# A change to a kernel

A Trainium2 kernel in raw Bass. Each change is traced through the code before it is run; then its result is given, and at the end why.

## The inputs

From the reference program:

~~~python
D_MODEL = 1024
BATCH = 1
SEQ = 2048
DEPTH = 1
CHUNK = 64
CONV_WIDTH = 3
D_CONV = D_MODEL
HEAD_DIM = 64
N_HEADS = D_MODEL // HEAD_DIM
D_RWKV = N_HEADS * HEAD_DIM
DECAY_RANK = 64
AAA_RANK = 64
VMIX_RANK = 32
GATE_RANK = 128
N_EXPERTS = 32
N_GROUPS = 8
EXPERTS_PER_GROUP = N_EXPERTS // N_GROUPS
TOP_K = 2
D_EXPERT = 512
M_BLK = 128
NORM_EPS = 1e-6
LN_X_EPS = 64e-5
N_PLAIN = 3 * D_CONV + 2 * D_MODEL
N_SHIFT = 3 * D_RWKV + DECAY_RANK + AAA_RANK + GATE_RANK
N_IN = N_PLAIN + N_SHIFT
kernel_name = 'hybrid_conv_rwkv7_grouped_moe_trunk'
_drawn_inputs = setup_inputs
def setup_inputs(seed: int = 0) -> dict:
    key = jax.random.key(seed)
    ks = jax.random.split(key, 32)
    f32 = jnp.float32
    nrm = lambda k, shape, scale: jax.random.normal(k, shape, f32) * scale
    inv = lambda n: float(n) ** -0.5
    return {
        'x': nrm(ks[0], (BATCH, SEQ, D_MODEL), 1.0),
        'c': nrm(ks[1], (BATCH, D_MODEL), 1.0),
        'w_ada': nrm(ks[2], (DEPTH, D_MODEL, 6 * D_MODEL), 0.5 * inv(D_MODEL)),
        'b_ada': nrm(ks[3], (DEPTH, 6 * D_MODEL), 0.01),
        'norm1_gain': 1.0 + nrm(ks[4], (DEPTH, D_MODEL), 0.05),
        'norm2_gain': 1.0 + nrm(ks[5], (DEPTH, D_MODEL), 0.05),
        'w_in': nrm(ks[6], (DEPTH, D_MODEL, N_IN), inv(D_MODEL)),
        'token_mu': jax.random.uniform(ks[7], (DEPTH, N_SHIFT), f32),
        'conv_w': nrm(ks[8], (DEPTH, CONV_WIDTH, D_CONV), inv(CONV_WIDTH)),
        'w0': jnp.linspace(-6.0, -1.0, D_RWKV, dtype=f32)[None, :] + nrm(ks[9], (DEPTH, D_RWKV), 0.1),
        'decay_up': nrm(ks[10], (DEPTH, DECAY_RANK, D_RWKV), 0.1 * inv(DECAY_RANK)),
        'a0': nrm(ks[11], (DEPTH, D_RWKV), 0.1),
        'aaa_up': nrm(ks[12], (DEPTH, AAA_RANK, D_RWKV), 0.5 * inv(AAA_RANK)),
        'gate_up': nrm(ks[13], (DEPTH, GATE_RANK, D_RWKV), inv(GATE_RANK)),
        'k_k': 0.85 + nrm(ks[14], (DEPTH, D_RWKV), 0.05),
        'k_a': 1.0 + nrm(ks[15], (DEPTH, D_RWKV), 0.05),
        'r_k': nrm(ks[16], (DEPTH, N_HEADS, HEAD_DIM), 0.1),
        'ln_x_w': 1.0 + nrm(ks[17], (DEPTH, D_RWKV), 0.05),
        'ln_x_b': nrm(ks[18], (DEPTH, D_RWKV), 0.01),
        'vmix_down': nrm(ks[19], (DEPTH - 1, D_MODEL, VMIX_RANK), inv(D_MODEL)),
        'vmix_up': nrm(ks[20], (DEPTH - 1, VMIX_RANK, D_RWKV), inv(VMIX_RANK)),
        'v0': nrm(ks[21], (DEPTH - 1, D_RWKV), 0.1),
        'w_out': nrm(ks[22], (DEPTH, D_MODEL, D_MODEL), inv(D_MODEL)),
        'w_router': nrm(ks[23], (D_MODEL, N_EXPERTS), inv(D_MODEL)),
        'router_bias': nrm(ks[24], (N_EXPERTS,), 0.01),
        'w_expert_in': nrm(ks[25], (DEPTH, N_EXPERTS, D_MODEL, 2 * D_EXPERT), inv(D_MODEL)),
        'w_expert_out': nrm(ks[26], (DEPTH, N_EXPERTS, D_EXPERT, D_MODEL), inv(D_EXPERT)),
        'final_gain': 1.0 + nrm(ks[27], (D_MODEL,), 0.05),
    }
def setup_inputs(seed=0):
    import zlib
    import numpy as np
    out = dict(_drawn_inputs(seed))
    spreads = {}
    factors = {'decay_up': 8.0,
     'a0': 4.535,
     'k_k': 4.097,
     'k_a': 3.375,
     'ln_x_w': 3.959,
     'ln_x_b': 34.188}
    for name, (base, spread) in spreads.items():
        noise = np.random.default_rng([zlib.crc32(name.encode()), seed]).standard_normal(out[name].shape)
        drawn = base * np.exp(spread * noise) if base else spread * noise
        out[name] = __import__('jax').numpy.asarray(drawn.astype(out[name].dtype))
    for name, factor in factors.items():
        out[name] = (out[name] * factor).astype(out[name].dtype)
    return out
~~~

## The kernel

This version passes the check below. Parts that the changes do not touch are left out, as marked.

~~~python
import math
from contextlib import ExitStack
import concourse.bass as bass
from concourse import mybir
F32 = mybir.dt.float32
I32 = mybir.dt.int32
U32 = mybir.dt.uint32
ALU = mybir.AluOpType
ACT = mybir.ActivationFunctionType
AX = mybir.AxisListType
ds = bass.ds
P = 128
D = 1024
KT = D // P
T = 2048
G = 512
NG = T // G
C = 64
NC = G // C
STEPS = KT * NG
NTILE = T // P
# ... lines 22 to 28 left out
NBLK = (T * 2 + NE * (P - 1)) // P
EPS = 1e-6
LNX_EPS = 64e-5
DECAY_SCALE = -math.exp(-0.5)
TINY_SHIFT = 2.0 ** 30
N_PLAIN = 5 * D
RANK_COL = N_PLAIN + 3 * D
COLS = [("k", N_PLAIN + D), ("r", N_PLAIN), ("v", N_PLAIN + 2 * D), ("ch", 2 * D), ("cc", D), ("cb", 0),
        ("ga", 3 * D), ("gb", 4 * D)]
(Q_MUR, Q_MUK, Q_MUV, Q_KK, Q_KA, Q_A0, Q_W0, Q_RK, Q_LNW, Q_LNB, Q_CW0, Q_CW1, Q_CW2, Q_N1, Q_OMR, Q_OMK,
# ... lines 39 to 61 stand in the diff
ON_DVE = [u for u in PLAN if u[0] != "TR"]
def build(nc, io, out):
    ctx = ExitStack()
    with ctx:
        names = """consts_ready c_sig cond_ready par_rows par_T par_ready ada_done ada_row ada_T ada_col
        mod_ready xn_ready rw_in parq_step rank_done rank_carry rank_scaled rank_mixed rank_out rank_saved
        cleared ups_in gate_in wa_in gd_in par_step zdec_done zaaa_done cum_done norm_done center_done
        var_done gup_done bonus_done proj_done sg_ready a_ready carry_saved ksq_ready norm_max rk_ready
        rkbd_ready kk_ready b_ready ch_copied u_carry u_made cb_gated x_done u_done s_done y_done x_copied
        x_begun x_ahead yT_summed Q_near u_copied S_updated S_init yT_copied merged_ready merged_out gram_done
        gram_evac T_seeded Q_half Q_seeded tok_copied wo_in bcast_rows mix_done mixed x1_ready xn2_ready
        logit_done logit_copied aff_ready rank_mm hot_ready idx_mm idx_ready dest_ready blk_ready gu_done
        sig_ready silu_ready act_ready actT_done actT_ready y2_done y_dve y12 x2_ready o_ready shift_scaled
        shifted operands gates branch km_step rn_step P_step hats rs_step yc_step post_step conv_step sumsq
        ln_done rstd tr_done T_act T_dve index_col chain patterns ada_trip pair_go""".split()
        S = {n: ctx.enter_context(nc.semaphore(n)) for n in names}
# ... lines 78 to 86 left out
        def dram(name, shape, dt=F32):
            return nc.dram_tensor(name, shape, dt, kind="Internal").ap()
        rank_s = dram("rank_s", [2, P, T])
        merged_s = dram("merged_s", [D, T])
        x1_s = dram("x1_s", [T, D])
        xn2_s = dram("xn2_s", [T, D])
# ... lines 93 to 96 left out
        PJ = banks[0:2]
        M0, M1 = banks[2], banks[3]
        SA, SB, SC, SD = DUO[0][:, 1, :], DUO[1][:, 0, :], DUO[1][:, 1, :], DUO[0][:, 0, :]
# ... lines 100 to 120 left out
        hT = sb(main, "hT", [P, KT, T])
# ... lines 122 to 160 left out
        AR = [sb(p4, f"AR{x}", [P, NC, 2 * HD]) for x in range(2)]
        LTb = [sb(p4, f"LTb{x}", [P, NC, 2 * HD]) for x in range(2)]
        GKb = [sb(p4, f"GKb{x}", [P, NC, 2 * HD]) for x in range(2)]
        Tm = sb(p4, "Tm", [P, NC, HD])
        Qm = [sb(p4, f"Qm{x}", [P, NC, HD]) for x in range(2)]
        Zm = sb(p4, "Zm", [P, NC, HD])
        Bb = sb(p4, "Bb", [P, NC, HD])
        Kb = sb(p4, "Kb", [P, NC, HD])
        tok = [sb(p4, f"tok{x}", [P, 3, NC, HD]) for x in range(2)]
# ... lines 170 to 173 left out
        Pb = sb(p4, "Pb", [P, NC, C + 1])
# ... lines 175 to 193 left out
        pcs = [sb(p4, f"pcs{x}", [P, NC]) for x in range(2)]
# ... lines 195 to 275 left out
        def last(i):
            return isinstance(i, int)
# ... lines 278 to 294 left out
        def new8(n):
            return isinstance(n, int) and n < NF
# ... lines 297 to 299 left out
        NDV, NTK = len(ON_DVE), len(ON_ACT)
        def wait_gram(eng, i, u):
            eng.wait_ge(S["gram_done"], i * NUSE + use_at[u] + 1)
        def wait_evac(eng, i, u):
            if u in evac_at:
                eng.wait_ge(S["gram_evac"], i * NDV + evac_at[u] + 1)
            else:
                eng.wait_ge(S["tok_copied"], i * NTK + tok_at[u] + 1)
        def bank(u):
            return PAIRS[pair_of(u)][u[2]]
        def first(i):
            return isinstance(i, int) and i == 0
# ... lines 312 to 316 left out
        XB, YB = PJ, (M0, M1)
        X_LAST, Y_LAST = (SD, SA), (SB, SC)
        def prior(i):
            return None if isinstance(i, int) and i == 0 else i - 1
        def prior2(i):
            return None if isinstance(i, int) and i < 2 else i - 2
# ... lines 323 to 325 left out
        def _(sp):
# ... lines 327 to 387 left out
            def load_step(ct, g, final=False):
# ... lines 389 to 396 left out
                if turn:
                    for j in range(6):
                        sp.wait_ge(S["proj_done"], i * 8 + j + 1)
                        load_col(j, ct + 1)
                if prior2(i) is not None:
# ... lines 402 to 409 left out
                if turn:
                    for j in (6, 7):
                        sp.wait_ge(S["proj_done"], i * 8 + j + 1)
# ... lines 413 to 420 left out
            sp.wait_ge(S["proj_done"], 8 * STEPS)
# ... lines 422 to 427 left out
            def load5(n, s):
                if not (isinstance(n, int) and n < 2):
# ... lines 430 to 476 left out
            def load_expert(n, s, stored=None):
# ... lines 478 to 481 left out
                if stored is not None:
# ... lines 483 to 522 left out
        def _(pool):
# ... lines 524 to 535 left out
            def over8(m):
                return m.unsqueeze(1).to_broadcast([P, NC, HD])
            def hat(i, p, M, n):
                pool.wait_ge(S["operands"], i * 5 + 2)
                pool.wait_ge(S["operands"], i * 5 + n)
                nc.gpsimd.tensor_tensor(M[:, :, :], M[:, :, :],
                                        pcs[p][:, :].unsqueeze(2).to_broadcast([P, NC, HD]), ALU.mult)\
                    .then_inc(S["hats"], 1)
            def seeds(i, p):
                wait_evac(pool, i, ("L", 0, 1, 0))
                nc.gpsimd.tensor_tensor(Tm[:, :, :], Tm[:, :, :], over8(idents[:, :]), ALU.add).then_inc(S["T_seeded"], 1)
                wait_evac(pool, i, ("LT", 0, 0, 0))
# ... lines 548 to 557 left out
                wait_gram(pool, i, ("GK", 0, 1, 0))
# ... lines 559 to 586 left out
            def gather(n, s):
                if not (isinstance(n, int) and n < 2):
# ... lines 589 to 620 left out
        def _(pe):
# ... lines 622 to 689 left out
            def zdec(i):
                pe.wait_ge(S["wa_in"], i * 16 + 16)
                pe.wait_ge(S["ups_in"], tile_no(i) * 32 + 32)
                if not first(i):
                    pe.wait_ge(S["tok_copied"], i * NTK)
# ... lines 695 to 698 left out
            def norm(i):
                pe.wait_ge(S["ksq_ready"], i + 1)
                pe.wait_ge(S["a_ready"], i + 1)
                if prior2(i) is not None:
                    pe.wait_ge(S["yT_summed"], i - 1)
# ... lines 704 to 706 left out
            def gup(i):
                pe.wait_ge(S["gd_in"], i * 16 + 16)
                pe.wait_ge(S["gate_in"], tile_no(i) * 16 + 16)
                if prior2(i) is None:
# ... lines 711 to 714 left out
            def bonus(i):
                pe.wait_ge(S["rk_ready"], i + 1)
                pe.wait_ge(S["rkbd_ready"], i + 1)
                if prior2(i) is None:
                    pe.wait_ge(S["norm_max"], i + 1)
                else:
                    pe.wait_ge(S["rs_step"], i * 2 - 3)
                mm(M0[:, :], rkbd[:, :], rk[:, :], start=True, stop=True).then_inc(S["bonus_done"], 1)
            def centred(q, bk=M1):
                pe.wait_ge(S["yT_summed"], q + 1)
                mm(bk[:, :], center[:, :], yT[:, :], start=True, stop=True).then_inc(S["center_done"], 1)
            def variance(q, bk=M0):
                pe.wait_ge(S["yc_step"], q * 2 + 2)
                mm(bk[:, :], ones_bd[:, :], sq[:, :], start=True, stop=True).then_inc(S["var_done"], 1)
            released = [(S["shifted"], 3, 1), (S["shifted"], 3, 2), (S["shifted"], 3, 3), (S["ch_copied"], 1, 1), (S["u_made"], 1, 1),
                        (S["cb_gated"], 1, 1), (S["gates"], 2, 1), (S["gates"], 2, 2)]
# ... lines 731 to 757 stand in the diff
                mm(xb[a][HALF[h], 2 * HD:3 * HD], GKb[p][HALF[a], 4 * h + k, HD:2 * HD], tok[p][HALF[a], 0, 2 * k + h, :],
                   start=True, stop=True).then_inc(S["x_begun"], 1)
            def seq_x(q, c, p, xb=XB):
                if c == 0:
                    pe.wait_ge(S["S_init"], q + 1)
                else:
                    pe.wait_ge(S["S_updated"], q * NC + c)
                    pe.wait_ge(S["u_copied"], q * NC + c)
                pe.sem_inc(S["pair_go"])
                k, a = divmod(c, 2)
                mm(xb[a][HALF[a], 0:HD], GKb[p][HALF[a], 4 * a + k, HD:2 * HD], tok[p][HALF[a], 0, 2 * k + a, :],
                   start=True, stop=False)
                for h in (1 - a, a):
                    ins = mm(xb[h][HALF[h], 0:HD], AR[p][HALF[h], c, HD:2 * HD], St[HALF[h], c % 2, :],
                             start=h != a, stop=True)
                ins.then_inc(S["x_done"], 1)
            def seq_u(q, c, p, xb=XB):
                pe.wait_ge(S["x_copied"], q * NC + c + 1)
                pe.wait_ge(S["x_ahead"], q * NC + c + 1)
                pe.sem_inc(S["pair_go"])
                ha, h = HALF[c % 2], 1 - c % 2
                mm(xb[h][ha, 0:HD], Qm[p][HALF[h], slot_of(c), :], xsb[HALF[h], :], start=True, stop=False)
                for h in range(2):
                    ins = mm(xb[h][ha, 0:HD], Qm[p][HALF[h], slot_of(c), :], xs[HALF[h], :], start=h == c % 2, stop=True)
                ins.then_inc(S["u_done"], 1)
            def seq_sy(q, c, p, xb=XB, yb=YB):
                pe.wait_ge(S["u_copied"], q * NC + c + 1)
                if c:
                    pe.wait_ge(S["S_updated"], q * NC + c)
                elif not (isinstance(q, int) and q == STEPS - 1):
                    pe.wait_ge(S["branch"], q * 3 + 6)
                pe.sem_inc(S["pair_go"])
                k, a = divmod(c, 2)
                ha, cs = HALF[a], slice(c * C, c * C + C)
                for h in range(2):
                    mm(xb[a][HALF[h], HD:2 * HD], tok[p][ha, 2, 2 * k + h, :], tok[p][ha, 0, 2 * k + h, :],
                       start=True, stop=False)
                for h in range(2):
                    ins = mm(xb[a][HALF[h], HD:2 * HD], tok[p][ha, 1, 2 * k + h, :], ut[ha, h, :],
                             start=False, stop=True)
                ins.then_inc(S["s_done"], 1)
                for h in range(2):
                    mm(yb[a][HALF[h], cs], tok[p][ha, 0, 2 * k + h, :], GKb[p][ha, 4 * h + k, 0:HD],
                       start=True, stop=False)
                for h in range(2):
                    mm(yb[a][HALF[h], cs], ut[ha, h, :], LTb[p][ha, 4 * h + k, 0:HD], start=False, stop=h != a)
                for h in range(2):
# ... lines 805 to 811 stand in the diff
                    return [("LT", 0, b, 0)] if lv == 1 else [("T", lv - 1, b, 0)]
                if kind == "T":
                    return [("Z", lv, b, 0)] + ([("Q", lv - 1, b, 0)] if lv > 1 else [])
                if kind == "Q":
                    return [("Z", lv, b, 0)] + ([("Q", lv - 1, b, 0)] if lv > 1 else [])
                return []
            TILES = ((0, 0), (1, 1), (0, 1), (1, 0))
            def turned(kind, lv, p):
                k = lv % 2 * 2
                for b in range(2):
                    cs = slice(2 * (k + b), 2 * (k + b) + 2)
                    rows = (vt[:, P * (k + b):P * (k + b) + P], Bb[:, cs, :].rearrange("p c t -> p (c t)"),
                            Kb[:, cs, :].rearrange("p c t -> p (c t)"))[lv // 2]
                    tr(bank((kind, lv, b, 0))[:, 0:P], rows, ident[:, :]).then_inc(S["gram_done"], 1)
            def four_tiles(kind, lv, turns, p):
                bks = [bank((kind, lv, b, 0)) for b in range(2)]
                for k in range(2 * turns[0], 2 * turns[-1] + 2):
                    for n, (r, o) in enumerate(TILES):
                        rows, half = HALF[r], HALF[o]
                        a, h = (r, o) if kind == "Z" else (o, r)
                        c, e = 2 * k + a, 4 * h + k
                        one, two = bks[r][half, k * HD:k * HD + HD], bks[r][half, k * P:k * P + P]
                        if kind == "L":
                            ins = mm(one, AR[p][rows, c, HD:2 * HD], Bb[rows, c, :], start=True, stop=True)
                        elif kind == "LT":
                            ins = mm(two, Bb[rows, c, :], AR[p][rows, c, :], start=True, stop=True)
                        elif kind == "GK":
                            ins = mm(two, Kb[rows, c, :], AR[p][rows, c, :], start=True, stop=True)
                        elif kind == "Z":
# ... lines 841 to 845 left out
            def two_tiles(lv, p):
                bks = [bank(("Q", lv, b, 0)) for b in range(2)]
# ... lines 848 to 855 left out
            def product(i, p, kind, lv, turns):
                if 0 in turns:
                    reads = [r for b in range(2) for r in operands_of(kind, lv, b)]
                    held = [u for u in PLAN[:use_at[kind, lv, 0, 0]] if pair_of(u) == pair_of((kind, lv))]
                    reads += held[-2:]
                    if kind == "L" and not first(i):
                        pe.wait_ge(S["gram_evac"], i * NDV)
# ... lines 863 to 866 left out
                    if (kind, lv) == ("Z", 1):
                        pe.wait_ge(S["T_seeded"], i + 1)
                    if (kind, lv) == ("T", 1):
                        pe.wait_ge(S["Q_seeded"], i + 1)
                    if kind == "GK":
                        pe.wait_ge(S["operands"], i * 5 + 5)
                    if kind == "TR":
                        pe.wait_ge((S["shifted"], S["hats"], S["hats"])[lv // 2],
                                   (i * 3 + 3, i * 2 + 1, i * 2 + 2)[lv // 2])
                    pe.sem_inc(S["pair_go"])
                if kind == "TR":
                    turned(kind, lv, p)
                elif kind == "Q":
                    two_tiles(lv, p)
                else:
                    four_tiles(kind, lv, turns, p)
            def inverse_and_recurrence(i, p):
                q = prior(i)
                if q is not None:
                    seq_ahead(q, 0, 1 - p)
                pe.wait_ge(S["operands"], i * 5 + 4)
                for what, name, *more in SCHED:
                    if what == "use":
# ... lines 890 to 900 stand in the diff
                proj(i, 4)
            def tail(i, p):
                q = prior2(i)
                if q is not None:
                    pe.wait_ge(S["P_step"], i * 2 + 2)
                    centred(q)
                proj(i, 5)
                if q is not None:
                    variance(q)
                proj(i, 6)
                gup(i)
                proj(i, 7)
# ... lines 913 to 930 stand in the diff
                    pe.wait_ge(SL["mT_in"][s], uses(n) * 16)
                    if not (isinstance(n, int) and n < 2):
                        pe.wait_ge(S["mixed"], n - 1)
                ins = mm(banks[2 * s + j][:, :], mT[:, s, k, :], wo[:, k, j * 512:j * 512 + 512],
# ... lines 935 to 965 stand in the diff
                    out_mm(n, s, j, k)
            def xn_T(n, s):
                pe.wait_ge(S["xn2_ready"], n + 1)
                for half in range(2):
                    if not first(n):
                        pe.wait_ge((S["T_act"], S["T_dve"])[half], NTILE + n)
                    for k in range(4):
                        kk_ = 4 * half + k
                        ins = tr((SA, SB)[half][:, k * P:k * P + P], xn2[:, s, kk_ * P:kk_ * P + P], ident[:, :])
# ... lines 975 to 985 left out
            pe.wait_ge(S["rs_step"], STEPS * 2 - 1)
# ... lines 987 to 1071 left out
        def _(act):
# ... lines 1073 to 1123 left out
            def copy_begun(q, c, xb=XB):
                act.wait_ge(S["x_begun"], q * NC + c + 1)
                hp = HALF[1 - c % 2]
                fn(xsb[hp, :], xb[c % 2][hp, 2 * HD:3 * HD], ACT.Copy, scale=-1.0).then_inc(S["x_ahead"], 1)
            def copy_x(q, c, xb=XB):
                act.wait_ge(S["x_done"], q * NC + c + 1)
                for hp, bk in zip(HALF, xb):
                    ins = fn(xs[hp, :], bk[hp, 0:HD], ACT.Copy, scale=-1.0)
                ins.then_inc(S["x_copied"], 1)
            def copy_u(q, c, xb=XB):
                act.wait_ge(S["u_done"], q * NC + c + 1)
                ha = HALF[c % 2]
                for h in range(2):
                    ins = fn(ut[ha, h, :], xb[h][ha, 0:HD], ACT.Copy)
                ins.then_inc(S["u_copied"], 1)
            def copy_y(q, yb=YB):
                act.wait_ge(S["y_done"], q * NC + NC)
                if not first(q):
                    act.wait_ge(S["merged_ready"], q)
                for hp, bk in zip(HALF, yb):
                    ins = fn(yT[hp, :], bk[hp, :], ACT.Copy)
                ins.then_inc(S["yT_copied"], 1)
# ... lines 1146 to 1149 left out
            def rstd(q, bk=M0):
                act.wait_ge(S["var_done"], q + 1)
                fn(rs[:, :], bk[:, :], ACT.Ln, scale=1.0 / HD, bias=epsc[:, 1:2]).then_inc(S["rs_step"], 1)
                act.wait_ge(S["rs_step"], q * 2 + 1)
                fn(rs[:, :], rs[:, :], ACT.Exp, scale=-0.5).then_inc(S["rs_step"], 1)
            def step(i, p):
                q, q2 = prior(i), prior2(i)
                act.wait_ge(S["par_step"], i + 1)
                if not first(i):
                    act.wait_ge(S["shifted"], i * 3)
                fn(T3[:, :, 0:1], T3[:, :, G:G + 1], ACT.Copy, scale=nz[:, ds(group(i), 1)]).then_inc(S["carry_saved"], 1)
                act.wait_ge(S["carry_saved"], i + 1)
                def scaled(m, q_mu):
                    act.wait_ge(S["proj_done"], i * 8 + m + 1)
                    fn(T3[:, m, 1:G + 1], PJ[m % 2][:, :], ACT.Copy, scale=par[:, q_mu:q_mu + 1])\
                        .then_inc(S["shift_scaled"], 1)
                act.wait_ge(S["zdec_done"], i + 1)
                fn(sg[:, :], SB[:, :], ACT.Sigmoid, bias=par[:, Q_W0:Q_W0 + 1]).then_inc(S["sg_ready"], 1)
                act.wait_ge(S["zaaa_done"], i + 1)
# ... lines 1169 to 1180 stand in the diff
                    act.wait_ge(S["operands"], i * 5 - 2)
                    act.wait_ge(S["operands"], i * 5 - 3)
                fn(Pb[:, :, 1:C + 1], Pinv[:, :].rearrange("p (c t) -> p c t", t=C), ACT.Exp, scale=DECAY_SCALE)\
                    .then_inc(S["P_step"], 1)
                act.wait_ge(S["P_step"], i * 2 + 1)
                fn(Pinv[:, :], Pinv[:, :], ACT.Exp, scale=-DECAY_SCALE).then_inc(S["P_step"], 1)
                act.wait_ge(S["norm_max"], i + 1)
                fn(rn[:, :], rn[:, :], ACT.Ln, scale=TINY_SHIFT).then_inc(S["rn_step"], 1)
                act.wait_ge(S["rn_step"], i * 2 + 1)
                fn(rn[:, :], rn[:, :], ACT.Exp, scale=-0.5, bias=epsc[:, 2:3]).then_inc(S["rn_step"], 1)
                act.wait_ge(S["proj_done"], i * 8 + 4)
                fn(chs[:, :], PJ[1][:, :], ACT.Copy).then_inc(S["ch_copied"], 1)
                if q2 is not None:
                    centre(q2)
                    rstd(q2)
                act.wait_ge(S["proj_done"], i * 8 + 7)
                act.wait_ge(S["u_made"], i + 1)
                fn(chs[:, :], PJ[0][:, :], ACT.Sigmoid).then_inc(S["gates"], 1)
                act.wait_ge(S["proj_done"], i * 8 + 8)
                if q2 is not None:
                    act.wait_ge(S["post_step"], q2 * 4 + 4)
                fn(gg[p][:, :], PJ[1][:, :], ACT.Sigmoid).then_inc(S["gates"], 1)
                def copy_tok(m):
                    u = ("TR", m, 1, 0)
                    k = m % 2 * 2
                    wait_gram(act, i, u)
                    fn(tok[p][:, m // 2, 2 * k:2 * k + 4, :].rearrange("p (b h) t -> p b (h t)", b=2),
                       DUO[pair_of(u)][:, :, 0:P], ACT.Copy).then_inc(S["tok_copied"], 2)
                turned = None
                if q is not None:
# ... lines 1211 to 1217 stand in the diff
                        if name == "u":
                            copy_u(q, more[0])
                    if turned is not None:
                        copy_tok(turned)
# ... lines 1222 to 1242 stand in the diff
            centre(STEPS - 1, SA)
            rstd(STEPS - 1, SB)
            def norm2(n, s):
                act.wait_ge(S["x1_ready"], n + 1)
                if not first(n):
                    act.wait_ge(S["sumsq"], NTILE + n)
                fn(sq5[:, :], x1t[:, s], ACT.Square, accum_out=st5[:, s, 0:1]).then_inc(S["sumsq"], 1)
                act.wait_ge(S["sumsq"], NTILE + n + 1)
                fn(st5[:, s, 1:2], st5[:, s, 0:1], ACT.Ln, scale=1.0 / D, bias=epsc[:, 0:1]).then_inc(S["ln_done"], 1)
# ... lines 1252 to 1271 left out
            def xT_half(n, s):
                act.wait_ge(S["tr_done"], 4 * NTILE + n * 2 + 1)
                if not (isinstance(n, int) and n < 2):
# ... lines 1275 to 1282 left out
            def actT(n, s):
                act.wait_ge(S["actT_done"], n + 1)
                if not (isinstance(n, int) and n < 2):
# ... lines 1286 to 1317 left out
        def _(dve):
# ... lines 1319 to 1335 left out
            for lv in range(7):
                link(V.tensor_scalar(geq[:, lv, :], lx[:, :], float(2 ** lv), None, ALU.is_ge))
            for j, v in enumerate((1.0, 2.0, 64.0)):
                link(V.tensor_scalar(gequ[:, j, :], ux[:, :], v, None, ALU.is_ge))
            for lv in range(1, 6):
                link(V.tensor_tensor(mlev[:, lv - 1, :], geq[:, lv, :], geq[:, lv + 1, :], ALU.subtract))
# ... lines 1342 to 1447 left out
            def S_update(q, c, p, xb=XB):
                dve.wait_ge(S["s_done"], q * NC + c + 1)
                if c:
                    dve.wait_ge(S["S_updated"], q * NC + c)
                V.scalar_tensor_tensor(out=St[:, (c + 1) % 2, :], in0=St[:, c % 2, :], scalar=pcs[p][:, c:c + 1],
                                       in1=xb[c % 2][:, HD:2 * HD], op0=ALU.mult, op1=ALU.add)\
                    .then_inc(S["S_updated"], 1)
            def y_sum(q, yb=YB):
                dve.wait_ge(S["yT_copied"], q + 1)
                for h in range(2):
                    other = by_half(yT[HALF[h], :])[:, 1 - h]
                    ins = V.tensor_tensor(other, other, by_half(yb[1 - h][HALF[h], :])[:, 1 - h], ALU.add)
                ins.then_inc(S["yT_summed"], 1)
            def post(q, p, ks=range(5)):
                if 0 in ks:
                    dve.wait_ge(S["rs_step"], q * 2 + 2)
                    dve.wait_ge(S["yc_step"], q * 2 + 1)
                    V.tensor_tensor(yc[:, :], yc[:, :], rs[:, :], ALU.mult).then_inc(S["post_step"], 1)
                if 1 in ks:
                    dve.wait_ge(S["post_step"], q * 4 + 1)
                    V.tensor_scalar(yc[:, :], yc[:, :], parQ[:, Q_LNW:Q_LNW + 1], parQ[:, Q_LNB:Q_LNB + 1],
                                    ALU.mult, ALU.add).then_inc(S["post_step"], 1)
                if 2 in ks:
                    dve.wait_ge(S["post_step"], q * 4 + 2)
                    V.tensor_tensor(yc[:, :], yc[:, :], bv[p][:, :], ALU.add).then_inc(S["post_step"], 1)
                if 3 in ks:
                    dve.wait_ge(S["post_step"], q * 4 + 3)
                    V.tensor_tensor(yc[:, :], yc[:, :], gg[p][:, :], ALU.mult).then_inc(S["post_step"], 1)
                if 4 in ks:
                    dve.wait_ge(S["post_step"], q * 4 + 4)
                    if not first(q):
                        dve.wait_ge(S["merged_out"], q * 16)
                    V.tensor_tensor(mg[:, :], yc[:, :], conv[p][:, :], ALU.add).then_inc(S["merged_ready"], 1)
            def mixed(i, m, t, q_om):
                dve.wait_ge(S["shift_scaled"], i * 3 + m + 1)
                if m == 2 and not first(i):
                    wait_gram(dve, i - 1, ("TR", 1, 1, 0))
                V.scalar_tensor_tensor(out=t[:, :], in0=PJ[m % 2][:, :], scalar=par[:, q_om:q_om + 1],
                                       in1=T3[:, m, 0:G], op0=ALU.mult, op1=ALU.add).then_inc(S["shifted"], 1)
            def start_seq(q):
                if not first(q):
                    dve.wait_ge(S["S_updated"], q * NC)
# ... lines 1490 to 1492 left out
            def step(i, p):
                q, q2 = prior(i), prior2(i)
                if q is not None:
                    dve.wait_ge(S["par_step"], i)
                    dve.wait_ge(S["gates"], i * 2)
                if q2 is not None:
                    V.tensor_copy(parQ[:, :], PT[:, :, ds(q2 // NG, 1)].rearrange("p a b -> p (a b)"))\
                        .then_inc(S["parq_step"], 1)
                    dve.wait_ge(S["parq_step"], i - 1)
                V.tensor_copy(par[:, :], PT[:, :, ds(i // NG, 1)].rearrange("p a b -> p (a b)"))\
                    .then_inc(S["par_step"], 1)
                dve.wait_ge(S["par_step"], i + 1)
                if not first(i):
# ... lines 1506 to 1511 stand in the diff
                    dve.wait_ge(S["operands"], i * 5)
                V.tensor_tensor_scan(out=Pinv[:, :], data0=run[:, :], data1=sg[:, :], initial=0.0,
                                     op0=ALU.mult, op1=ALU.add).then_inc(S["cum_done"], 1)
                dve.wait_ge(S["a_ready"], i + 1)
                V.tensor_scalar(km[:, :], at[:, :], par[:, Q_KA:Q_KA + 1], par[:, Q_OKA:Q_OKA + 1],
                                ALU.mult, ALU.add).then_inc(S["km_step"], 1)
# ... lines 1518 to 1528 stand in the diff
                dve.wait_ge(S["rn_step"], i * 2 + 2)
                V.scalar_tensor_tensor(out=kk[:, :], in0=kt[:, :], scalar=par[:, Q_KK:Q_KK + 1], in1=rn[:, :],
                                       op0=ALU.mult, op1=ALU.mult).then_inc(S["kk_ready"], 1)
                if q2 is not None:
                    dve.wait_ge(S["y_done"], i * NC - NC)
                    dve.wait_ge(S["S_updated"], i * NC - NC)
                if q is not None:
                    start_seq(q)
                dve.wait_ge(S["P_step"], i * 2 + 1)
# ... lines 1538 to 1555 left out
                dve.wait_ge(S["proj_done"], i * 8 + 5)
# ... lines 1557 to 1566 left out
                dve.wait_ge(S["proj_done"], i * 8 + 6)
                V.tensor_tensor(cg[:, :], PJ[1][:, :], cg[:, :], ALU.mult).then_inc(S["cb_gated"], 1)
                if q2 is not None:
                    post(q2, p)
# ... lines 1571 to 1581 left out
                def evacuate(kind, lv, b):
                    u = (kind, lv, b, 0)
                    wait_gram(dve, i, u)
                    V.tensor_tensor((LTb if kind == "LT" else GKb)[p][:, 4 * b:4 * b + 4, :],
                                    bank(u)[:, :].rearrange("p (c t) -> p c t", t=P),
                                    over(mN[:, :], 4), ALU.mult).then_inc(S["gram_evac"], 1)
                def evacuate_both(kind, lv):
                    u = (kind, lv, 1, 0)
                    wait_gram(dve, i, u)
                    bk = DUO[pair_of(u)][:, :, 0:4 * HD].rearrange("p b (c t) -> p b c t", t=HD)
                    to = {"L": Tm, "Z": Zm, "T": Tm, "Q": Qm[p]}[kind][:, :, :].rearrange("p (b c) t -> p b c t", b=2)
                    if kind in ("L", "Z"):
                        mask = m0s[:, :] if kind == "L" else mlevs[:, lv - 1, :]
# ... lines 1595 to 1598 left out
                    ins.then_inc(S["gram_evac"], 2)
                def half_seeds():
                    dve.wait_ge(S["gram_evac"], i * NDV + evac_at["LT", 0, 1, 0] + 1)
# ... lines 1602 to 1605 left out
                def hop(name, c):
                    if q is not None and name == "sy":
                        S_update(q, c, 1 - p)
                done = None
                for n, (what, name, *more) in enumerate(SCHED):
                    if what == "use" and name != "TR" and 1 in more[1]:
                        if name not in ("LT", "GK"):
                            evacuate_both(name, more[0])
                        else:
                            evacuate(name, more[0], 0)
                            if SCHED[n + 1][0] == "hop":
                                hop(*SCHED[n + 1][1:])
                                done = n + 1
                            evacuate(name, more[0], 1)
                            if name == "LT":
# ... lines 1621 to 1640 stand in the diff
                dve.wait_ge(S["mix_done"], n + 1)
                if not (isinstance(n, int) and n < 2):
                    dve.wait_ge(SL["x1_out"][s], (n // 2) * 16)
                    dve.wait_ge(S["sumsq"], NTILE + n - 1)
                    dve.wait_ge(S["xn2_ready"], n - 1)
                for j in range(2):
                    ins = V.tensor_tensor(x1t[:, s, 512 * j:512 * j + 512], banks[2 * s + j][:, :],
                                          g1b[:, 512 * j:512 * j + 512], ALU.mult)
                ins.then_inc(S["mixed"], 1)
                dve.wait_ge(S["mixed"], n + 1)
                dve.wait_ge(SL["x5_in"][s], uses(n) * 16)
                V.tensor_tensor(x1t[:, s], x1t[:, s], x5[:, s], ALU.add).then_inc(S["x1_ready"], 1)
            def scale5(n, s):
                dve.wait_ge(S["rstd"], NTILE + n + 1)
                if not (isinstance(n, int) and n < 2):
# ... lines 1656 to 1665 left out
            post(STEPS - 1, 1)
# ... lines 1667 to 1766 left out
            def xT_half(n, s):
                dve.wait_ge(S["tr_done"], 4 * NTILE + n * 2 + 2)
                if not (isinstance(n, int) and n < 2):
# ... lines 1770 to 1774 left out
            def swiglu(n, s):
# ... lines 1776 to 1778 left out
                if not (isinstance(n, int) and n < 2):
                    dve.wait_ge(S["actT_done"], n - 1)
                V.tensor_tensor(actb[:, s], banks[1][:, :], gsig[:, s], ALU.mult).then_inc(S["act_ready"], 1)
            def y_half(n, s):
                dve.wait_ge(S["y2_done"], n + 1)
                if not (isinstance(n, int) and n < 2):
# ... lines 1785 to 1833 left out
def kernel(**inputs):
# ... lines 1835 to 1840 left out
    for name in _INS:
        a = _np.ascontiguousarray(inputs[name])
        arrays[f"in_{name}_dram"] = a
        io[name] = nc.dram_tensor(f"in_{name}_dram", a.shape, _mybir.dt.from_np(a.dtype), kind="ExternalInput").ap()
    out = nc.dram_tensor("out_0_dram", (1, T, D), F32, kind="ExternalOutput").ap()
# ... lines 1846 to 1848 left out
~~~

## The check

Each version is built for the chip and then run in the instruction-level simulator with its race detector on. The run must end, and the outputs must be finite and agree with the reference within bounds. A version can fail by a data race, a semaphore race, a deadlock, NaN or inf, wrong values, a read of memory that it has not written, or a refusal by the build. The simulator fills memory that was never written with NaN and refuses most reads of bytes that still belong to an earlier tile.

## Change 1, to the kernel above

~~~diff
--- before.py
+++ after.py
@@ -39,23 +39,20 @@
  Q_OMV, Q_OKA) = range(18)
 NLOAD = 14
 NQ = 18
-def level(lv, hops):
-    return [("Z", lv, (0, 1)), hops[0], ("TR", lv - 1, (0, 1)), hops[1], ("T", lv, (0, 1)), hops[2],
-            ("Q", lv, (0, 1)), hops[3]]
+HALF_NC = NC // 2
 def sched_plan():
-    n = [(kind, c) for c in range(NC) for kind in ("x", "u", "sy")]
-    plan = [("L", 0, (0, 1)), n[0], ("LT", 0, (0,)), n[1], ("LT", 0, (1,)), n[2], ("GK", 0, (0,)), n[3],
-            ("GK", 0, (1,)), n[4]]
-    plan += level(1, [n[5], None, n[6], n[7]])
-    for lv in range(2, 5):
-        plan += level(lv, n[4 * lv:4 * lv + 4])
-    plan += [("Z", 5, (0, 1)), n[20], ("TR", 4, (0, 1)), n[21], ("TR", 5, (0, 1)), n[22], ("Q", 5, (0, 1)), n[23]]
-    return [("hop" if x[0] in ("x", "u", "sy") else "use",) + x for x in plan if x]
+    n = iter([(kind, c) for c in range(HALF_NC) for kind in ("x", "u", "sy")])
+    plan = [("L", 0, (0, 1)), ("LT", 0, (0,)), next(n), ("LT", 0, (1,)), ("GK", 0, (0,)), next(n), ("GK", 0, (1,))]
+    for lv in range(1, 6):
+        plan += [("Z", lv, (0, 1)), next(n), ("TR", lv - 1, (0, 1)), next(n)]
+        plan += [("T", lv, (0, 1)) if lv < 5 else ("TR", 5, (0, 1)), ("Q", lv, (0, 1))]
+    return [("hop" if x[0] in ("x", "u", "sy") else "use",) + x for x in plan]
 SCHED = sched_plan()
 PLAN = [(name, lv, b, 0) for what, name, *more in SCHED if what == "use" and 1 in more[1]
         for lv in more[:1] for b in range(2)]
 NUSE = len(PLAN)
-assert [x[1:] for x in SCHED if x[0] == "hop"] == [(k, c) for c in range(NC) for k in ("x", "u", "sy")]
+assert [x[1:] for x in SCHED if x[0] == "hop"] == [(k, c) for c in range(HALF_NC)
+                                                         for k in ("x", "u", "sy")]
 def pair_of(u):
     return 1 if u[0] in ("LT", "Z", "T") or u[:2] == ("TR", 5) else 0
 ON_ACT = [u for u in PLAN if u[0] == "TR"]
@@ -731,27 +728,33 @@
             def wait_released(j, i):
                 signal, per_step, nth = released[j]
                 pe.wait_ge(signal, i * per_step + nth)
-            def proj(i, j):
+            def proj(i, j, hops={}, p=0):
                 pe.wait_ge(w_in_sem[j], tile_no(i) * 16 + 16)
                 if j >= 2:
                     wait_released(j - 2, i)
                 elif not first(i):
                     wait_released(j + 6, i - 1)
                     if prior2(i) is not None:
-                        pe.wait_ge(S["S_updated"], (i - 1) * NC)
+                        pe.wait_ge(S["S_updated"], (i - 2) * NC + HALF_NC)
                 for k in range(KT):
                     ins = mm(PJ[j % 2][:, :], w[:, j, k, :], hT[:, k, ds(group(i) * G, G)],
                              start=k == 0, stop=k == KT - 1)
-                ins.then_inc(S["proj_done"], 1)
+                    if k == KT - 1:
+                        ins.then_inc(S["proj_done"], 1)
+                    if k in hops:
+                        name, c = hops[k]
+                        {"x": seq_x, "u": seq_u, "sy": seq_sy}[name](i - 2, c, p, X_LAST)
             def seq_ahead(q, c, p, xb=XB):
+                if xb is X_LAST:
+                    pe.wait_ge(S["gram_evac"], q * NDV + (NDV if c == 0 else 2 * NDV))
+                    pe.wait_ge(S["tok_copied"], q * NTK + (NTK if c == 0 else 2 * NTK))
                 if c == 0:
-                    if isinstance(q, int) and q == STEPS - 1:
-                        pe.wait_ge(S["yT_summed"], q)
-                    else:
+                    if xb is XB:
                         pe.wait_ge(S["gates"], q * 2 + 4)
                     pe.wait_ge(S["gram_evac"], q * NDV + NDV)
                     pe.wait_ge(S["tok_copied"], q * NTK + NTK)
                     pe.wait_ge(S["Q_seeded"], q + 1)
+                if c == 0 or xb is X_LAST:
                     pe.sem_inc(S["pair_go"])
                 k, a = divmod(c, 2)
                 h = 1 - a
@@ -805,7 +808,7 @@
                     ins = mm(yb[h][HALF[h], cs], St[HALF[h], c % 2, :], AR[p][HALF[h], c, 0:HD],
                              start=h != a, stop=True)
                 ins.then_inc(S["y_done"], 1)
-                if c + 1 < NC:
+                if c + 1 < NC and not (xb is XB and c + 1 == HALF_NC):
                     seq_ahead(q, c + 1, p, xb)
             def operands_of(kind, lv, b):
                 if kind == "Z":
@@ -890,11 +893,17 @@
                         product(i, p, name, *more)
                     elif q is not None:
                         {"x": seq_x, "u": seq_u, "sy": seq_sy}[name](q, more[0], 1 - p)
-            def head(i):
+            def head(i, p):
                 zdec(i)
                 zaaa(i)
-                proj(i, 0)
-                proj(i, 1)
+                if prior2(i) is None:
+                    proj(i, 0)
+                    proj(i, 1)
+                else:
+                    seq_ahead(i - 2, HALF_NC, p, X_LAST)
+                    late = [(kind, c) for c in range(HALF_NC, NC) for kind in ("x", "u", "sy")]
+                    proj(i, 0, dict(zip(range(1, 7), late[:6])), p)
+                    proj(i, 1, dict(zip(range(2, 8), late[6:])), p)
                 proj(i, 2)
                 norm(i)
                 proj(i, 3)
@@ -913,18 +922,18 @@
                 bonus(i)
                 inverse_and_recurrence(i, p)
             pe.wait_ge(S["cleared"], 5)
-            head(0)
+            head(0, 0)
             tail(0, 0)
-            head(1)
+            head(1, 1)
             tail(1, 1)
-            head(2)
+            head(2, 0)
             with pe.Fori(1, STEPS // 2 - 1) as h:
                 tail(h * 2, 0)
-                head(h * 2 + 1)
+                head(h * 2 + 1, 1)
                 tail(h * 2 + 1, 1)
-                head(h * 2 + 2)
+                head(h * 2 + 2, 0)
             tail(STEPS - 2, 0)
-            head(STEPS - 1)
+            head(STEPS - 1, 1)
             tail(STEPS - 1, 1)
             def out_mm(n, s, j, k):
                 if j == 0 and k == 0:
@@ -935,31 +944,37 @@
                          start=k == 0, stop=k == KT - 1)
                 if j == 1 and k == KT - 1:
                     ins.then_inc(S["mix_done"], 1)
-            pe.wait_ge(S["S_updated"], (STEPS - 1) * NC)
-            pe.wait_ge(S["yT_summed"], STEPS - 1)
+            pe.wait_ge(S["S_updated"], (STEPS - 2) * NC + HALF_NC)
             pe.wait_ge(S["wo_in"], 32)
-            parts = [(0, 0, j, k) for j in range(2) for k in range(KT)] + [(1, 1, 0, k) for k in range(KT)]
+            parts = iter([(0, 0, j, k) for j in range(2) for k in range(KT)]
+                         + [(1, 1, j, k) for j in range(2) for k in range(KT)][:2 * KT - 4])
+            seq_ahead(STEPS - 2, HALF_NC, 0, X_LAST)
+            for c in range(HALF_NC, NC):
+                seq_x(STEPS - 2, c, 0, X_LAST)
+                out_mm(*next(parts))
+                seq_u(STEPS - 2, c, 0, X_LAST)
+                out_mm(*next(parts))
+                seq_sy(STEPS - 2, c, 0, X_LAST)
+                out_mm(*next(parts))
             seq_ahead(STEPS - 1, 0, 1, X_LAST)
             for c in range(NC):
                 seq_x(STEPS - 1, c, 1, X_LAST)
-                out_mm(*parts[3 * c])
+                out_mm(*next(parts))
                 seq_u(STEPS - 1, c, 1, X_LAST)
-                if c == 0:
+                if c == 1:
                     centred(STEPS - 2, M1)
-                if c == 1:
+                if c == 2:
                     variance(STEPS - 2, M1)
-                out_mm(*parts[3 * c + 1])
+                if c == 6:
+                    pe.wait_ge(S["rs_step"], STEPS * 2 - 3)
+                out_mm(*next(parts))
                 seq_sy(STEPS - 1, c, 1, X_LAST, Y_LAST)
-                out_mm(*parts[3 * c + 2])
-            pe.wait_ge(S["rs_step"], STEPS * 2 - 3)
-            for k in range(2):
-                out_mm(1, 1, 1, k)
             pe.wait_ge(S["S_updated"], STEPS * NC)
             centred(STEPS - 1, SA)
-            for k in range(2, 4):
+            for k in range(4, 6):
                 out_mm(1, 1, 1, k)
             variance(STEPS - 1, SB)
-            for k in range(4, KT):
+            for k in range(6, KT):
                 out_mm(1, 1, 1, k)
             def out_half(n, s, j):
                 for k in range(KT):
@@ -1169,12 +1184,24 @@
                 if not first(i):
                     act.wait_ge(S["b_ready"], i)
                 fn(at[:, :], SC[:, :], ACT.Sigmoid, bias=par[:, Q_A0:Q_A0 + 1]).then_inc(S["a_ready"], 1)
+                if q2 is not None:
+                    for c in range(HALF_NC, HALF_NC + 2):
+                        copy_begun(q2, c, X_LAST)
+                        copy_x(q2, c, X_LAST)
+                        copy_u(q2, c, X_LAST)
                 scaled(0, Q_MUK)
                 act.wait_ge(S["shifted"], i * 3 + 1)
                 if not first(i):
                     act.wait_ge(S["branch"], i * 3 - 2)
                 fn(sq[:, :], kt[:, :], ACT.Square, scale=par[:, Q_KK:Q_KK + 1]).then_inc(S["ksq_ready"], 1)
+                if q2 is not None:
+                    for c in range(HALF_NC + 2, NC):
+                        copy_begun(q2, c, X_LAST)
+                        copy_x(q2, c, X_LAST)
+                        copy_u(q2, c, X_LAST)
                 scaled(1, Q_MUR)
+                if q2 is not None:
+                    copy_y(q2)
                 scaled(2, Q_MUV)
                 act.wait_ge(S["cum_done"], i + 1)
                 if not first(i):
@@ -1211,7 +1238,7 @@
                     copy_begun(q, 0)
                 for what, name, *more in SCHED:
                     if what == "hop" and q is not None:
-                        if name == "sy" and more[0] + 1 < NC:
+                        if name == "sy" and more[0] + 1 < HALF_NC:
                             copy_begun(q, more[0] + 1)
                         if name == "x":
                             copy_x(q, more[0])
@@ -1222,21 +1249,25 @@
                         turned = None
                     if what == "use" and name == "TR":
                         turned = more[0]
-                if q is not None:
-                    copy_y(q)
             act.wait_ge(S["cleared"], 5)
             step(0, 0)
             step(1, 1)
             with act.Fori(1, STEPS // 2) as h:
                 step(h * 2, 0)
                 step(h * 2 + 1, 1)
+            for c in range(HALF_NC, NC):
+                copy_begun(STEPS - 2, c, X_LAST)
+                copy_x(STEPS - 2, c, X_LAST)
+                copy_u(STEPS - 2, c, X_LAST)
             for c in range(NC):
                 copy_begun(STEPS - 1, c, X_LAST)
                 copy_x(STEPS - 1, c, X_LAST)
+                if c == 0:
+                    copy_y(STEPS - 2)
                 copy_u(STEPS - 1, c, X_LAST)
-                if c == 0:
+                if c == 1:
                     centre(STEPS - 2, M1)
-                if c == 1:
+                if c == 2:
                     rstd(STEPS - 2, M1)
             copy_y(STEPS - 1, Y_LAST)
             act.wait_ge(S["post_step"], STEPS * 4 - 7)
@@ -1506,6 +1537,9 @@
                     dve.wait_ge(S["bonus_done"], i)
                 V.tensor_scalar(rkbd[:, :], ones_bd[:, :], par[:, Q_RK:Q_RK + 1], None, ALU.mult)\
                     .then_inc(S["rkbd_ready"], 1)
+                if q2 is not None:
+                    for c in range(HALF_NC, HALF_NC + 2):
+                        S_update(q2, c, p, X_LAST)
                 mixed(i, 0, kt, Q_OMK)
                 dve.wait_ge(S["sg_ready"], i + 1)
                 if not first(i):
@@ -1518,11 +1552,16 @@
                 dve.wait_ge(S["km_step"], i * 2 + 1)
                 dve.wait_ge(S["shifted"], i * 3 + 1)
                 V.tensor_tensor(km[:, :], km[:, :], kt[:, :], ALU.mult).then_inc(S["km_step"], 1)
+                if q2 is not None:
+                    for c in range(HALF_NC + 2, NC):
+                        S_update(q2, c, p, X_LAST)
                 mixed(i, 1, rt, Q_OMR)
                 dve.wait_ge(S["shifted"], i * 3 + 2)
                 dve.wait_ge(S["km_step"], i * 2 + 2)
                 dve.wait_ge(S["cum_done"], i + 1)
                 V.tensor_tensor(rk[:, :], rt[:, :], km[:, :], ALU.mult).then_inc(S["rk_ready"], 1)
+                if q2 is not None:
+                    y_sum(q2)
                 mixed(i, 2, vt, Q_OMV)
                 dve.wait_ge(S["norm_done"], i + 1)
                 V.tensor_scalar(rn[:, :], M0[:, :], 1e-24, None, ALU.max).then_inc(S["norm_max"], 1)
@@ -1621,20 +1660,22 @@
                                 half_seeds()
                     if what == "hop" and n != done:
                         hop(name, more[0])
-                if q is not None:
-                    y_sum(q)
             step(0, 0)
             step(1, 1)
             with dve.Fori(1, STEPS // 2) as h:
                 step(h * 2, 0)
                 step(h * 2 + 1, 1)
+            for c in range(HALF_NC, NC):
+                S_update(STEPS - 2, c, 0, X_LAST)
             start_seq(STEPS - 1)
             for c in range(NC):
+                if c == 1:
+                    y_sum(STEPS - 2)
                 S_update(STEPS - 1, c, 1, X_LAST)
                 if c == 0:
                     dve.wait_ge(S["branch"], STEPS * 3)
-                if 2 <= c < 7:
-                    post(STEPS - 2, 0, [c - 2])
+                if 3 <= c:
+                    post(STEPS - 2, 0, [c - 3])
             y_sum(STEPS - 1, Y_LAST)
             dve.wait_ge(S["bcast_rows"], 64)
             def residual(n, s):
~~~

### Trace

1. The diff in order:
- Schedule: `HALF_NC = 4`; hops cover chunks 0..3 only; `SCHED` changes, `PLAN` and the use order do not.
- `proj`: takes `hops`; its PJ wait becomes `(i - 2) * NC + HALF_NC`; it can call `seq_*` on `X_LAST` = (SD, SA).
- `seq_ahead`: new `gram_evac` and `tok_copied` waits for `X_LAST`; the `yT_summed` wait goes.
- `seq_sy`: does not look ahead to chunk 4 on `XB`.
- `head(i, p)`: runs chunks 4..7 of step i-2.
- PE tail: chunks 4..7 of step 30, then 0..7 of step 31, with `out_mm` between.
- ACT: `copy_begun/x/u` and `copy_y` move into `step` and the tail.
- DVE: `S_update` and `y_sum` move likewise.

2. Constants. STEPS = 8 * 4 = 32, NC = 8. `PLAN` holds two uses each of L, LT, GK, Z1..Z5, T1..T4, Q1..Q5 and TR0..TR5. Non-TR: 17 * 2 = 34 = NDV. TR: 6 * 2 = 12 = NTK. `evacuate` adds 1, `evacuate_both` adds 2, `copy_tok` adds 2, so each step adds 34 to `gram_evac` and 12 to `tok_copied`. Over 32 steps that is 1088 and 384.

3. Schedule: is TR5, which has no hop behind it, still copied? In ACT, `if turned is not None:` stands in the loop body beside the hop test, so the item ("Q", 5) triggers `copy_tok(5)`. Bank reuse: TR5 and Z5 share pair 1, TR4 and Q5 share pair 0, and `held[-2:]` is computed from `PLAN`, whose use order does not change, so those waits stay as they were.

4. PJ banks: does `proj(i, 0)` overwrite x data of chunks 0..3? The wait is `S_updated >= (i - 2) * 8 + 4`. For i = 2 that is 4, meaning chunk 3 of step 0 has been read by DVE; it also follows `copy_x` and `copy_u` through `s_done`. For i = 17 it is 124 = 15 * 8 + 4. The release is exact.

5. SD and SA: could `seq_ahead(i - 2, 4, p, X_LAST)` overwrite an unread Q5 or TR4? With q = i - 2 and c = 4 the waits are `gram_evac >= q * 34 + 68 = i * 34` and `tok_copied >= i * 12`. For i = 2 these are 68 and 24, the totals of steps 0 and 1. They are reachable, since DVE and ACT finish step i-1 before entering step i. The other direction, L of step i into pair 0, sits behind `operands`, whose producer waits for `y_done` and `S_updated` of `i * NC - NC`. Both directions close.

6. Double buffers: AR, LTb, GKb, Qm, tok, pcs of parity p are now read in head(i) for step i-2. DVE's printed wait for `y_done >= (i - 1) * 8` precedes its later operand work, and that count includes chunk 7 of step i-2. The lines that write `pcs` and `AR` are left out, but that wait stands before `start_seq` and the operand block.

7. Cross-engine order in head(i), for i = 2. PE: ahead 4, then x4, u4, sy4, x5, u5, sy5 within `proj(2, 0)`, with `proj_done` at k = 7. ACT copies chunks 4 and 5 before `scaled(0)`, and DVE updates 4 and 5 before `mixed(0)`. Next PE runs chunks 6 and 7 inside `proj(2, 1)`; ACT's copies follow Square, which needs `mixed(0)`, which needs only `proj_done` 17. DVE's updates 6 and 7 follow the km work. `scaled(1)` comes after the copies, and u7 at k = 6 does not need it. No cycle here. `norm(2)` waits for `yT_summed >= 1`, supplied by `y_sum(0)` before `mixed(2)`; `copy_y(0)` needs only `y_done` 8. M0 is therefore held until y is read.

8. Tail, step 30. `seq_ahead(30, 4, 0, X_LAST)` waits for `gram_evac >= 30 * 34 + 68 = 1088` and `tok_copied >= 30 * 12 + 24 = 384`. Both equal the totals of step 2. Chunks 5, 6, 7 ask for the same numbers. These pass.

9. Tail, step 31, chunk 0. `seq_ahead(31, 0, 1, X_LAST)` takes the c == 0 branch: 31 * 34 + 34 = 1088 and 31 * 12 + 12 = 384. Passes. `seq_x`, `out_mm`, `seq_u`, `out_mm` follow, then `seq_sy(31, 0, 1, X_LAST, Y_LAST)`.

10. That `seq_sy` ends with `if c + 1 < NC and not (xb is XB and c + 1 == HALF_NC): seq_ahead(q, c + 1, p, xb)`, here `seq_ahead(31, 1, 1, X_LAST)`. Does the new wait suit step 31? `xb is X_LAST` holds and c = 1, so the line is `pe.wait_ge(S["gram_evac"], q * NDV + (NDV if c == 0 else 2 * NDV))` = 31 * 34 + 68 = 1122. The total is 1088, so 34 are missing. The next line asks `tok_copied >= 31 * 12 + 24 = 396` against 384.

11. Could anything supply the missing counts? `gram_evac` is incremented on DVE by `evacuate` and `evacuate_both`, which sit inside `step`; `step` runs for i = 0, 1 and 2..31. `tok_copied` comes from `copy_tok`, also inside ACT's `step`. After the loops DVE does `S_update(31, 0)`, then goes to c = 1, where `S_update(31, 1)` waits for `s_done` 250, which PE gives only past the blocked wait. ACT goes on to `copy_begun(31, 1)`, which waits for `x_begun` 250, the very product behind the wait. Neither engine can reach further code, so unseen later increments on them could not help either. The parity argument of the head case (q + 2 = i) simply has no step 33 here.

12. Remaining tail places. `parts` holds 16 + 12 = 28 items; the loops take 12 + 16 = 28 of them (chunks 4..7 of step 30 three each, then two per chunk over eight chunks), leaving k = 4..7 for the explicit calls. The `rs_step >= 61` wait before the `out_mm` at c == 6 is met by `rstd(STEPS - 2, M1)` in order, had execution got there. `y_sum(30)` follows `S_update(31, 0)` and `copy_y(30)`, which need nothing beyond chunk 0. No further fault found.

13. Weighing. The loop body's riskiest access, SD/SA in head, is closed by the 2 * NDV wait. The same expression on step 31, chunk 1 demands 1122 of a possible 1088, on every schedule, and nothing found earlier stops the run. The forecast is that PE stalls in the last recurrence while ACT and DVE wait on it: a deadlock.

Verdict before the run: it deadlocks (chance of passing: 2 in 100).

### Result

The version deadlocked.

~~~text
DeadlockException: Deadlock detected!
simulate(): machine quiescent with 26 timeline(s) still parked — deadlock:
  core 0 I-352: parked on SemWait { wait: SyncWait { sync_type: semaphore, id: 161, ant_name: Some("merged_ready"), wait_mode: sem_ge_imm, wait_value: Some(31), wait_reg: None }, receive_overhead_ns: 0 }
  core 0 I-6076: parked on SemWait { wait: SyncWait { sync_type: semaphore, id: 164, ant_name: Some("gram_evac"), wait_mode: sem_ge_imm, wait_value: Some(1122), wait_reg: None }, receive_overhead_ns: 12 }
  core 0 I-7583: parked on SemWait { wait: SyncWait { sync_type: semaphore, id: 153, ant_name: Some("x_begun"), wait_mode: sem_ge_imm, wait_value: Some(250), wait_reg: None }, receive_overhead_ns: 8 }
  core 0 I-8997: parked on SemWait { wait: SyncWait { sync_type: semaphore, id: 150, ant_name: Some("s_done"), wait_mode: sem_ge_imm, wait_value: Some(250), wait_reg: None }, receive_overhead_ns: 11 }
[cut]
~~~

## Trying a fix

Trace steps 10 and 11 found this fault: I-6076 is parked on `gram_evac` 1122 = 31 * 34 + 68, against a total of 1088. The parked waits for `x_begun` 250 and `s_done` 250 follow from it. The adjacent `tok_copied` wait for 396 against 384 has the same slip.

~~~diff
--- before.py
+++ after.py
@@ -747,6 +747,7 @@
             def seq_ahead(q, c, p, xb=XB):
                 if xb is X_LAST:
-                    pe.wait_ge(S["gram_evac"], q * NDV + (NDV if c == 0 else 2 * NDV))
-                    pe.wait_ge(S["tok_copied"], q * NTK + (NTK if c == 0 else 2 * NTK))
+                    rounds = 1 if c == 0 or (isinstance(q, int) and q == STEPS - 1) else 2
+                    pe.wait_ge(S["gram_evac"], (q + rounds) * NDV)
+                    pe.wait_ge(S["tok_copied"], (q + rounds) * NTK)
                 if c == 0:
                     if xb is XB:
~~~

Every chunk of step 31 now asks for 1088 and 384, which `seq_ahead(31, 0, 1, X_LAST)` already needs, and no later product uses SD or SA as gram banks. Chunks 4..7 of earlier steps keep their waits for the following step. The new risk is what the stall hid: the end of the recurrence, where `out_mm` enters M1 before the explicit `rs_step` wait. ACT's own `rs_step` wait before its chunk 3 copies orders that write, so a pass is likely. Chance of passing: 84 in 100.

The patched version passed the check.

The pass confirms that the rest of the tail completes once step 31 asks for totals that exist; it proves no single line, and the patched version was not run on a chip. The patch cures the fault and gives up no overlap or part of the change. The repeated waits at chunks 1..7 of step 31 add no order beyond chunk 0. No other printed place needs mending.

## Why change 1 failed

The deciding rule is arithmetic in the code: a wait above a semaphore's last total is never met. Before the change, `seq_ahead` waited for the gram counts only at c == 0 and for `q * NDV + NDV`, the total after the step itself, so no call counted on a step after the last. A chip would hang as well; the Trainium skill's page on debugging hangs lists unsatisfiable semaphore waits as a cause (not run).

The trace in hindsight. The forecast was right. Steps 10 and 11 decided it and hold. Step 12 is loose on one point: `parts` gives c == 6 its first `out_mm`, already on M1, ahead of the explicit `rs_step` wait. ACT's wait inside `rstd(STEPS - 2, M1)`, which precedes its chunk 3 copies, orders that write. Step 6 rested partly on left-out lines that write `AR` and `pcs`, and step 3 partly on left-out waits in `product`. The patched version keeps the schedule, the head interleaving and the tail order of steps 3 to 7 and 12, so its pass agrees with the safety found there, in the simulator.

To carry over. When a helper with a wait that counts a following step's increments is also called for the last step, compute the wait at that last call and compare it with the semaphore's final total, including look-ahead calls made inside other helpers.
